# A change to a kernel

A Trainium2 kernel in Tile. Each change is traced through the code before it is run; then its result is given, and at the end why.

## The inputs

From the reference program:

~~~python
D_MODEL = 2048
BATCH = 1
SEQ = 256
DEPTH = 2
DEC_BATCH = 8
DEC_SEQ = 4
PAST_LEN = 2048
PAGE_SIZE = 128
N_MIXERS = 2
N_CONV_LAYERS = (DEPTH + 1) // 2
N_SSM_LAYERS = DEPTH // 2
N_META = 16
D_CONV = D_MODEL
CONV_WIDTH = 3
SSM_GROUP_WIDTH = 16
SSM_GROUPS = D_MODEL // SSM_GROUP_WIDTH
SSM_STATE = 64
D_FF = 4 * D_MODEL
NORM_EPS = 1e-6
kernel_name = "hybrid_shortconv_s5_decoder_step"
~~~

The reference program's inputs, by name, type and shape:

~~~text
x_prompt: float32 [1, 256, 2048]
x_sample: float32 [8, 4, 2048]
state_conv: float32 [1, 8, 2, 2048]
state_ssm_re: float32 [1, 8, 128, 64]
state_ssm_im: float32 [1, 8, 128, 64]
meta_tokens: float32 [16, 2048]
norm_mixer: float32 [2, 2048]
norm_mlp: float32 [2, 2048]
norm_final: float32 [2048]
conv_w_in: float32 [1, 2048, 6144]
conv_w: float32 [1, 3, 2048]
conv_w_out: float32 [1, 2048, 2048]
ssm_lambda_re: float32 [1, 128, 64]
ssm_lambda_im: float32 [1, 128, 64]
ssm_log_step: float32 [1, 128]
ssm_b_re: float32 [1, 128, 64, 16]
ssm_b_im: float32 [1, 128, 64, 16]
ssm_c_re: float32 [1, 128, 16, 64]
ssm_c_im: float32 [1, 128, 16, 64]
ssm_d: float32 [1, 2048]
ssm_glu_w_a: float32 [1, 2048, 2048]
ssm_glu_w_b: float32 [1, 2048, 2048]
mlp_w_up: float32 [2, 2048, 8192]
mlp_w_down: float32 [2, 8192, 2048]
~~~

## The kernel

This version passes the check below. Parts that the changes do not touch are left out, as marked.

~~~python
import math
from contextlib import ExitStack
import concourse.bass as bass
import concourse.tile as tile
from concourse import mybir
from concourse.masks import make_identity
F32 = mybir.dt.float32
F32R = mybir.dt.float32r
I32 = mybir.dt.int32
AF = mybir.ActivationFunctionType
ALU = mybir.AluOpType
PSUM = bass.MemoryType.PSUM
DRAM = bass.MemoryType.DRAM
P = 128
D = 2048
DFF = 8192
NT = D // P
NK = 76
NP = 68
NS = 8
NM = 4
NL = NK - NM
N0 = 4 * NK
N1 = 4 * NL
EPS = 1e-6
LOOK = 2
NRAW = 4
PARTS = (6, 10)
NPHASE1 = 4
class WeightStream:
    def __init__(self, nc, pool, slots):
        self.nc, self.pool, self.slots = nc, pool, slots
        self.raw, self.split = {}, {}
        self.idx = 0
        self.ndma = 0
        self.nprep = 0
    def dma_to(self, n):
        while self.ndma < min(n, len(self.slots)):
            r = self.pool.tile([P, 2, 512], F32, tag="raw", name="raw", bufs=NRAW)
            self.nc.sync.dma_start(out=r, in_=self.slots[self.ndma][0])
            self.raw[self.ndma] = r
            self.ndma += 1
    def prep_to(self, n):
        while self.nprep < min(n, len(self.slots)):
            i = self.nprep
            self.dma_to(i + 1)
            r = self.raw.pop(i)
            hi = self.pool.tile([P, 2, 512], F32R, tag="whi", name="whi", bufs=3)
            lo = self.pool.tile([P, 2, 512], F32R, tag="wlo", name="wlo", bufs=3)
            self.nc.scalar.activation(out=hi, in_=r, func=AF.Copy)
            eng = self.nc.gpsimd if self.slots[i][1] == "pool" else self.nc.vector
            eng.tensor_tensor(out=lo, in0=r, in1=hi.bitcast(F32), op=ALU.subtract)
            self.split[i] = (hi, lo)
            self.nprep += 1
    def take(self):
        i = self.idx
        self.prep_to(i + LOOK + 1)
        self.dma_to(i + LOOK + 1 + NRAW)
        self.idx += 1
        return self.split.pop(i)
def build(ctx, tc, I, O, dbg=None):
    nc = tc.nc
    V, S, G, T = nc.vector, nc.scalar, nc.gpsimd, nc.tensor
    cp = ctx.enter_context(tc.tile_pool(name="cp", bufs=1))
    wp = ctx.enter_context(tc.tile_pool(name="wp", bufs=1))
    rp = ctx.enter_context(tc.tile_pool(name="rp", bufs=1))
    tp = ctx.enter_context(tc.tile_pool(name="tp", bufs=2))
    pp = ctx.enter_context(tc.tile_pool(name="pp", bufs=1, space=PSUM))
    dp = ctx.enter_context(tc.tile_pool(name="dp", bufs=1, space=DRAM))
    ctx.enter_context(tc.manual_schedule())
    def psum():
        return pp.tile([P, 512], F32, tag="ps", name="ps", bufs=7)
    def psum1():
        return pp.tile([P, 512], F32, tag="px", name="px", bufs=1)
    slots = []
    def wslot(w, k0, c0, eng="dve"):
        slots.append((w[k0 * P:(k0 + 2) * P, c0:c0 + 512].rearrange("(t p) c -> p t c", p=P), eng))
    def wgroup(w, kts, c0, eng="dve"):
        for k0 in range(kts[0], kts[-1] + 1, 2):
            wslot(w, k0, c0, eng)
    KALL = list(range(NT))
    K1 = list(range(PARTS[0]))
    K2 = list(range(PARTS[0], NT))
    def wmlp(l):
        up, down = I["mlp_w_up"][l], I["mlp_w_down"][l]
        for f in range(9):
            if f < 8:
                for mg in range(2):
                    wgroup(up, KALL, f * 1024 + mg * 512)
            if f > 0:
                for mg in range(4):
                    wgroup(down, list(range((f - 1) * 8, f * 8)), mg * 512)
# ... lines 93 to 107 left out
    W = WeightStream(nc, wp, slots)
    tasks = []
    bg = []
    heavy = [True]
    def later(fn, delay=1, front=False):
        if front:
            i = 0
            while i < len(tasks) and tasks[i][2]:
                i += 1
            tasks.insert(i, (W.idx + delay, fn, True))
        else:
            tasks.append((W.idx + delay, fn, False))
    pend = []
    def run_pend():
        p = pend[:]
        pend.clear()
        for f in reversed(p):
            f()
    def pop_tasks(n):
        run_pend()
        if tasks and tasks[0][2] and tasks[0][0] <= W.idx:
            tasks.pop(0)[1]()
            if heavy[0]:
                return
        k = 0
        i = 0
        while i < len(tasks) and k < n:
            if not tasks[i][2] and tasks[i][0] <= W.idx:
                tasks.pop(i)[1]()
                k += 1
            else:
                i += 1
    def flush():
        while tasks or pend:
            run_pend()
            if tasks:
                tasks.pop(0)[1]()
    def group(kts, rhs, n, rate=1, fast=False):
        ps = [psum() for _ in range(4)]
        def mm(m, kk, si, hi, lo):
            xh, xl = rhs(kts[si + kk])
            o = ps[m][:, :n]
            wh, wl = hi[:, kk, m * P:(m + 1) * P], lo[:, kk, m * P:(m + 1) * P]
            T.matmul(out=o, lhsT=wh, rhs=xh, start=si == 0 and kk == 0, stop=False)
            T.matmul(out=o, lhsT=wh, rhs=xl, start=False, stop=False)
            T.matmul(out=o, lhsT=wl, rhs=xh, start=False, stop=si + 2 >= len(kts) and kk == 1)
        for si in range(0, len(kts), 2):
            while si == 0 and len(tasks) > 3 and tasks[3][2]:
                tasks.pop(0)[1]()
            hi, lo = W.take()
            if si + 2 >= len(kts):
                order = [(m, kk) for m in range(4) for kk in range(2)]
            else:
                order = [(m, kk) for kk in range(2) for m in range(4 if si else 3)]
                if si == 0:
                    order += [(3, 0), (3, 1)]
            for m, kk in order[:4]:
                mm(m, kk, si, hi, lo)
            pop_tasks(rate)
            for m, kk in order[4:]:
                mm(m, kk, si, hi, lo)
            if len(tasks) > 5 or fast:
                pop_tasks(rate)
            else:
                run_pend()
            if bg:
                f = bg.pop(0)
                if f is not None:
                    f()
        return ps
    ident = cp.tile([P, P], F32, name="ident")
    ones = cp.tile([P, P], F32, name="ones")
    pv = cp.tile([P, P], F32, name="pv")
    a4 = cp.tile([P, 4, 64], F32, name="a4")
    h = cp.tile([P, NT, N0], F32, name="h")
    acc = cp.tile([P, N0], F32, name="acc")
    rstd = cp.tile([P, N0], F32, name="rstd")
    rstd2 = cp.tile([P, N0], F32, name="rstd2")
    one1 = cp.tile([P, 1], F32, name="one1")
    MIX, MLP, FIN, CONV = 0, 32, 64, 80
    def pcol(base, t):
        return pv[:, base + t:base + t + 1]
    V.memset(one1, 1.0)
    V.memset(ones, 1.0)
    make_identity(nc, ident)
    wc = tp.tile([P, 1], F32, tag="warm", name="wc")
    S.activation(out=wc, in_=one1, func=AF.Sqrt)
    xin = rp.tile([P, 2 * 8 * N0], F32, tag="HID", name="xin", bufs=2)
    xin2 = rp.tile([P, 2 * 8 * N0], F32, tag="HID", name="xin2", bufs=2)
    xc = [xin[:, 0:4096].rearrange("p (j c) -> p j c", j=4), xin2[:, 0:4096].rearrange("p (j c) -> p j c", j=4)]
    big = rp.tile([P, 12000], F32, tag="BIG", name="big")
    vyr = rp.tile([P, 2112], F32, tag="VYR", name="vyr")
    past = big[:, 6400:6656].rearrange("p (t r) -> p t r", t=NT)
    ncv = big[:, 6656:6944].rearrange("p (t r) -> p t r", t=NT)
    meta = I["meta_tokens"].rearrange("(k j) d -> k j d", j=4)
    xpr = I["x_prompt"][0].rearrange("(k j) d -> k j d", j=4)
    xsm = I["x_sample"]
    prow = xin[:, 4096:4096 + P]
    prow2 = xin[:, 4096 + P:4096 + 2 * P]
    def load_xp(c, n):
        nc.sync.dma_start(out=xc[c // 1024][NM:NP, :, c % 1024:c % 1024 + n], in_=xpr[:, :, c:c + n])
    load_xp(0, 256)
    nc.sync.dma_start(out=prow[0:32], in_=I["norm_mixer"].rearrange("l (t p) -> (l t) p", p=P))
    W.dma_to(1)
    load_xp(256, 256)
    load_xp(512, 512)
    W.dma_to(2)
    load_xp(1024, 512)
    W.dma_to(3)
    load_xp(1536, 512)
    W.dma_to(NRAW)
    for hf in range(2):
        G.dma_start(out=xc[hf][0:NM], in_=meta[:, :, hf * 1024:hf * 1024 + 1024])
        G.dma_start(out=xc[hf][NP:NK], in_=xsm[:, :, hf * 1024:hf * 1024 + 1024])
    G.dma_start(out=prow2[0:32], in_=I["norm_mlp"].rearrange("l (t p) -> (l t) p", p=P))
    G.dma_start(out=prow2[32:48], in_=I["norm_final"].rearrange("(t p) -> t p", p=P))
    G.dma_start(out=prow2[48:96], in_=I["conv_w"][0].rearrange("w (t p) -> (w t) p", p=P))
    scv = big[:16, 4096:4096 + D]
    for b in range(2):
        G.dma_start(out=scv[b * NS:(b + 1) * NS, :], in_=I["state_conv"][0][:, b, :])
    def cols(ap, n):
        v = ap.rearrange("p (j k) -> p j k", j=4)
        return v[:, :, v.shape[2] - n // 4:]
    def square_acc(t, n, eng=None):
        hv, av = cols(h[:, t, :], n), cols(acc[:, :n], n)
        if t == 0:
            S.activation(out=av, in_=hv, func=AF.Square)
            return
        sq = tp.tile([P, N0], F32, tag="sq", name="sq")
        S.activation(out=cols(sq[:, :n], n), in_=hv, func=AF.Square)
        pend.append(lambda: (eng or V).tensor_tensor(out=acc[:, :n], in0=acc[:, :n], in1=sq[:, :n], op=ALU.add))
    def norm_tile(x, t, n, base, eng=None):
        square_acc(t, n, eng)
        hv = cols(h[:, t, :], n)
        xh, xl = cols(x[:, 0, t, :n], n), cols(x[:, 1, t, :n], n)
        g = pcol(base, t)
        S.activation(out=xh, in_=hv, func=AF.Copy, scale=g)
        pend.append(lambda: V.scalar_tensor_tensor(out=xl, in0=hv, scalar=g, in1=xh.bitcast(F32),
                                                   op0=ALU.mult, op1=ALU.subtract))
    def rsqrt_from(ps, s, y, out, then=None):
        V.tensor_scalar(out=s, in0=ps, scalar1=1.0 / D, scalar2=EPS, op0=ALU.mult, op1=ALU.add)
        S.activation(out=out, in_=s, func=AF.Sqrt)
        def rest():
            V.reciprocal(out=y, in_=out)
            V.tensor_tensor(out=out, in0=y, in1=y, op=ALU.mult)
            V.scalar_tensor_tensor(out=out, in0=out, scalar=-0.5, in1=s, op0=ALU.mult, op1=ALU.mult)
            V.scalar_tensor_tensor(out=out, in0=out, scalar=1.5, in1=y, op0=ALU.add, op1=ALU.mult)
            if then is not None:
                then()
        pend.append(rest)
    def make_rstd(n, then=None):
        ps = psum1()
        T.matmul(out=ps[:, :n], lhsT=ones, rhs=acc[:, :n], start=True, stop=True)
        s = tp.tile([P, N0], F32, tag="sq", name="ns")
        y = tp.tile([P, N0], F32, tag="sq", name="ny")
        rsqrt_from(ps[:, :n], s[:, :n], y[:, :n], rstd[:, :n], then)
    xs = rp.tile([P, 2, NT, N0], F32R, tag="XS", name="xs")
    def params():
        ps = psum1()
        T.transpose(out=ps[:, :32], in_=prow[:32], identity=ident[:32, :32])
        V.tensor_copy(out=pv[:, :32], in_=ps[:, :32])
    def params2():
        ps = psum1()
        T.transpose(out=ps[:, :96], in_=prow2[:96], identity=ident[:96, :96])
        pend.append(lambda: V.tensor_copy(out=pv[:, 32:], in_=ps[:, :96]))
    def load_x(t, ps):
        for j in range(4):
            T.transpose(out=ps[:, j * NK:(j + 1) * NK],
                        in_=xc[t // 8][:NK, j, (t % 8) * P:(t % 8 + 1) * P], identity=ident[:NK, :NK])
        def copy():
            V.tensor_copy(out=h[:, t, :], in_=ps[:, :N0])
            norm_tile(xs, t, N0, MIX, G)
        pend.append(copy)
    for t in range(2):
        load_x(t, psum())
    params()
    run_pend()
    W.prep_to(1)
    for t in range(2, 6):
        load_x(t, psum())
        run_pend()
    W.prep_to(2)
    for t in range(6, 8):
        load_x(t, psum())
        run_pend()
    for t in range(8, NT):
        later(lambda t=t: load_x(t, psum1()), 1)
    later(params2, 7)
    def load_past():
        ps = psum1()
        for t in range(NT):
            T.transpose(out=ps[:, t * 16:(t + 1) * 16], in_=scv[:, t * P:(t + 1) * P], identity=ident[:16, :16])
        pend.append(lambda: V.tensor_copy(out=past, in_=ps[:, :256].rearrange("p (t r) -> p t r", t=NT)))
    def rstd_conv():
        make_rstd(N0, lambda: V.tensor_tensor(out=rstd2, in0=rstd, in1=rstd, op=ALU.mult))
    d_wk = dp.tile([2, 64, P, 64], F32, name="d_wk")
    d_c = dp.tile([2, 64, P, 16], F32, name="d_c")
    d_m1 = dp.tile([NT, 2, 64, 4, 2, 64], F32, name="d_m1")
    d_m2 = dp.tile([NT, 2, 64, 4, 2, 64], F32, name="d_m2")
    d_t = dp.tile([4, 16, P, 4, 16], F32, name="d_t")
    def prep_tasks():
        L = []
        st = {}
        LOG2E = 1.4426950408889634
        LN2H, LN2L = 0.693359375, -2.12194440e-4
        MAGIC = 12582912.0
        TWO_PI_A, TWO_PI_B = 6.28125, 1.9340515136718750e-3
        TWO_PI_C = 2 * math.pi - TWO_PI_A - TWO_PI_B
        EXPC = [1.0 / math.factorial(k) for k in range(9)]
        def nat(i, n=64):
            return st["vy"][:, i * 64:i * 64 + n]
        def t_alloc():
            st["vy"] = rp.tile([P, 2112], F32, tag="VYR", name="nat")
            st["big"] = rp.tile([P, 12000], F32, tag="BIG", name="prep")
            bg_ = st["big"]
            G.dma_start(out=nat(0), in_=I["ssm_lambda_re"][0])
            G.dma_start(out=nat(1), in_=I["ssm_lambda_im"][0])
            G.dma_start(out=nat(2, 1), in_=I["ssm_log_step"].rearrange("o g -> g o"))
            G.dma_start(out=nat(30, 16), in_=I["ssm_d"][0].rearrange("(g c) -> g c", c=16))
            G.dma_start(out=bg_[:, 0:1024], in_=I["ssm_b_re"][0].rearrange("g p c -> g (p c)"))
            G.dma_start(out=bg_[:, 1024:2048], in_=I["ssm_b_im"][0].rearrange("g p c -> g (p c)"))
        L.append(t_alloc)
        L += [None] * 3
        def vexp(x, out, ta, tb, tcc):
            V.tensor_scalar(out=ta, in0=x, scalar1=-87.0, scalar2=88.0, op0=ALU.max, op1=ALU.min)
            V.tensor_scalar(out=tb, in0=ta, scalar1=LOG2E, scalar2=MAGIC, op0=ALU.mult, op1=ALU.add)
            V.tensor_scalar(out=tb, in0=tb, scalar1=-MAGIC, scalar2=None, op0=ALU.add)
            V.scalar_tensor_tensor(out=ta, in0=tb, scalar=-LN2H, in1=ta, op0=ALU.mult, op1=ALU.add)
            V.scalar_tensor_tensor(out=ta, in0=tb, scalar=-LN2L, in1=ta, op0=ALU.mult, op1=ALU.add)
            V.tensor_scalar(out=tcc, in0=ta, scalar1=EXPC[8], scalar2=None, op0=ALU.mult)
            for k in range(7, 0, -1):
                V.scalar_tensor_tensor(out=tcc, in0=tcc, scalar=EXPC[k], in1=ta, op0=ALU.add, op1=ALU.mult)
            V.tensor_scalar(out=tcc, in0=tcc, scalar1=1.0, scalar2=None, op0=ALU.add)
            V.tensor_scalar(out=tb.bitcast(I32), in0=tb, scalar1=127.0, scalar2=8388608.0, op0=ALU.add, op1=ALU.mult)
            V.tensor_tensor(out=out, in0=tcc, in1=tb, op=ALU.mult)
        def t_exp():
            vexp(nat(2, 1), nat(3, 1), nat(4, 1), nat(5, 1), nat(6, 1))
            V.tensor_scalar(out=nat(7), in0=nat(0), scalar1=nat(3, 1), scalar2=None, op0=ALU.mult)
            vexp(nat(7), nat(24), nat(4), nat(5), nat(6))
        def t_trig():
# ... lines 348 to 354 left out
            V.tensor_scalar(out=r, in0=r, scalar1=-3.1415925, scalar2=3.1415925, op0=ALU.max, op1=ALU.min)
            S.activation(out=nat(25), in_=r, func=AF.Sin)
            V.scalar_tensor_tensor(out=n_, in0=r, scalar=-1.0, in1=r, op0=ALU.mult, op1=ALU.max)
            V.tensor_scalar(out=n_, in0=n_, scalar1=-1.0, scalar2=math.pi / 2, op0=ALU.mult, op1=ALU.add)
            S.activation(out=nat(26), in_=n_, func=AF.Sin)
        def cmul(o, a, b):
            t = nat(4)
            G.tensor_tensor(out=nat(o), in0=nat(a), in1=nat(b), op=ALU.mult)
            G.tensor_tensor(out=t, in0=nat(a + 1), in1=nat(b + 1), op=ALU.mult)
            G.tensor_tensor(out=nat(o), in0=nat(o), in1=t, op=ALU.subtract)
            G.tensor_tensor(out=nat(o + 1), in0=nat(a), in1=nat(b + 1), op=ALU.mult)
            G.tensor_tensor(out=t, in0=nat(a + 1), in1=nat(b), op=ALU.mult)
            G.tensor_tensor(out=nat(o + 1), in0=nat(o + 1), in1=t, op=ALU.add)
        def t_abar():
# ... lines 369 to 381 left out
            V.tensor_tensor(out=nat(7), in0=nr, in1=li, op=ALU.mult)
            V.tensor_tensor(out=nat(6), in0=nat(6), in1=nat(7), op=ALU.subtract)
            V.tensor_tensor(out=nat(17), in0=nat(6), in1=nat(27), op=ALU.mult)
        def t_pow():
            cmul(10, 8, 8)
            cmul(12, 10, 8)
            cmul(14, 10, 10)
            for n in range(1, 4):
                cmul(16 + 2 * n, 14 + 2 * n, 8)
        def t_a4():
            ps = psum1()
            for ri in range(2):
                T.transpose(out=ps[:64, ri * P:(ri + 1) * P], in_=nat(14 + ri), identity=ident)
            T.transpose(out=ps[:16, 256:256 + P], in_=nat(30, 16), identity=ident)
            V.tensor_copy(out=nat(28, P)[:16], in_=ps[:16, 256:256 + P])
            for g2 in range(2):
                sl = slice(g2 * 64, g2 * 64 + 64)
                re = ps[:64, 0:P].rearrange("p (q g) -> p q g", g=2)[:, :, g2]
                im = ps[:64, P:2 * P].rearrange("p (q g) -> p q g", g=2)[:, :, g2]
# ... lines 401 to 405 left out
        def t_w(ri, tau):
            bg_ = st["big"]
            b = [bg_[:, x * 1024:(x + 1) * 1024].rearrange("g (p c) -> g p c", c=16) for x in range(2)]
            tmp = bg_[:, 2048:3072].rearrange("g (p c) -> g p c", c=16)
            wb = bg_[:, 3072:7168].rearrange("g (p t c) -> g p t c", t=4, c=16)
            e = [nat(16 + 2 * tau + x).unsqueeze(2).to_broadcast([P, 64, 16]) for x in range(2)]
            o = wb[:, :, tau, :]
            G.tensor_tensor(out=o, in0=b[ri], in1=e[0], op=ALU.mult)
            G.tensor_tensor(out=tmp, in0=b[1 - ri], in1=e[1], op=ALU.mult)
            G.tensor_tensor(out=o, in0=o, in1=tmp, op=ALU.subtract if ri == 0 else ALU.add)
        def t_wm(ri, tau):
            bg_ = st["big"]
            wb = bg_[:, 3072:7168].rearrange("g (p t c) -> g p t c", t=4, c=16)
            mb = bg_[:, 7168:11264].rearrange("g (j c p) -> g j c p", j=4, c=16)
            S.activation(out=mb[:, 3 - tau], in_=wb[:, :, tau, :].rearrange("g p c -> g c p"), func=AF.Copy)
        def t_wout(ri):
            bg_ = st["big"]
            G.dma_start(out=d_wk[ri].rearrange("p g x -> g p x"),
                        in_=bg_[:, 3072:7168].rearrange("g (p x) -> g p x", p=64))
        def t_m1out(ri, a):
            for g in (2 * a, 2 * a + 1):
                G.dma_start(out=d_m1[:, g % 2, :, g // 2, ri, :],
                            in_=st["big"][g::8, 7168:11264].rearrange("t (x p) -> t x p", p=64))
        for ri in range(2):
            for tau in range(4):
                L.append(lambda ri=ri, tau=tau: t_w(ri, tau))
                L += [None, None]
            L += [None]
            for tau in range(4):
                L.append(lambda ri=ri, tau=tau: t_wm(ri, tau))
            L += [None, lambda ri=ri: t_wout(ri)]
            L += [lambda ri=ri, a=a: t_m1out(ri, a) for a in range(4)]
            L += [None] * 6
        def t_cload():
            bg_ = st["big"] = rp.tile([P, 12000], F32, tag="BIG", name="prep2")
            G.dma_start(out=bg_[:, 0:1024], in_=I["ssm_c_re"][0].rearrange("g c p -> g (c p)"))
            G.dma_start(out=bg_[:, 1024:2048], in_=I["ssm_c_im"][0].rearrange("g c p -> g (c p)"))
        def t_cneg():
            bg_ = st["big"]
            G.tensor_scalar(out=bg_[:, 1024:2048], in0=bg_[:, 1024:2048], scalar1=-1.0, scalar2=None, op0=ALU.mult)
        L.extend([t_cload, None, None, None, t_cneg])
        def cbuf(ri, hf):
            off = 4096 + ((ri * 2 + hf) % 2) * 2560
            return st["big"][:, off:off + 2560].rearrange("g (p i c) -> g p i c", p=32, i=5)
        def t_m2(ri, hf, i):
            bg_ = st["big"]
            ps_ = slice(hf * 32, hf * 32 + 32)
            c = [bg_[:, x * 1024:(x + 1) * 1024].rearrange("g (c p) -> g p c", c=16)[:, ps_, :] for x in range(2)]
            o = cbuf(ri, hf)[:, :, i, :]
            if i == 0:
                G.tensor_copy(out=o, in_=c[ri])
                return
            tmp = bg_[:, 2048:2560].rearrange("g (p c) -> g p c", c=16)
            a = [nat(8 + 2 * (i - 1) + x)[:, ps_].unsqueeze(2).to_broadcast([P, 32, 16]) for x in range(2)]
            G.tensor_tensor(out=o, in0=c[ri], in1=a[0], op=ALU.mult)
            G.tensor_tensor(out=tmp, in0=c[1 - ri], in1=a[1], op=ALU.mult)
            G.tensor_tensor(out=o, in0=o, in1=tmp, op=ALU.add if ri == 0 else ALU.subtract)
        def t_m2out(ri, hf, a):
            cb = cbuf(ri, hf)
            ps_ = slice(hf * 32, hf * 32 + 32)
            if a == 0:
                G.dma_start(out=d_c[ri].rearrange("p g x -> g p x")[:, ps_, :], in_=cb[:, :, 0, :])
            for g in (2 * a, 2 * a + 1):
                G.dma_start(out=d_m2[:, g % 2, ps_, g // 2, ri, :],
                            in_=cb[g::8, :, 1:5, :].rearrange("t p i c -> t p (i c)"))
        for ri in range(2):
            for hf in range(2):
                for i in range(5):
                    L.append(lambda ri=ri, hf=hf, i=i: t_m2(ri, hf, i))
                    L.append(None)
                for a in range(4):
                    L.append(lambda ri=ri, hf=hf, a=a: t_m2out(ri, hf, a))
        L += [None] * 4
        def t_kalloc():
            st["big"] = rp.tile([P, 12000], F32, tag="BIG", name="prep3")
            G.memset(st["big"][:, 7168:11264], 0.0)
            G.dma_start(out=d_t.rearrange("j c (a g) i e -> (j c a) (g i e)", a=2), in_=st["big"][:, 7168:11264])
        def kld(c):
            off = (c % 2) * 2560
            b = st["big"]
            return (b[:, off:off + 2048].rearrange("r (g x) -> r g x", g=32),
                    b[:, off + 2048:off + 2560].rearrange("r (g x) -> r g x", g=32))
        def t_kload(c):
            wl, cl = kld(c)
            gs = slice(c * 32, c * 32 + 32)
            G.dma_start(out=wl, in_=d_wk.rearrange("r p g x -> (r p) g x")[:, gs, :])
            G.dma_start(out=cl, in_=d_c.rearrange("r p g x -> (r p) g x")[:, gs, :])
        def ks():
            return st["big"][:64, 5120:7168].rearrange("r (g e) -> r g e", e=16)
        def t_kmm(c, part):
            wl, cl = kld(c)
            if part == 0:
                st["kps"] = psum1()
            ps = st["kps"]
            for g in range(part * 8, part * 8 + 8):
                T.matmul(out=ps[:64, g * 16:(g + 1) * 16], lhsT=wl[:, g, :], rhs=cl[:, g, :], start=True, stop=True)
            if part == 3:
                S.activation(out=ks()[:, c * 32:(c + 1) * 32, :], in_=ps[:64, :512].rearrange("r (g e) -> r g e", e=16),
                             func=AF.Copy)
        def t_d():
            tmp = st["big"][:16, 0:2048].rearrange("r (g e) -> r g e", e=16)
            G.tensor_tensor(out=tmp, in0=ident[:16, :16].unsqueeze(1).to_broadcast([16, P, 16]),
                            in1=nat(28, P)[:16].unsqueeze(2).to_broadcast([16, P, 16]), op=ALU.mult)
            G.tensor_tensor(out=ks()[:16], in0=ks()[:16], in1=tmp, op=ALU.add)
        def t_tout(tau, j):
            G.dma_start(out=d_t[j, :, :, j + tau, :], in_=ks()[tau * 16:(tau + 1) * 16])
        L.append(t_kalloc)
        L += [lambda: t_kload(0), lambda: t_kload(1)]
        L += [None] * 12
        for c in range(4):
            for part in range(4):
                L.append(lambda c=c, part=part: t_kmm(c, part))
            if c < 2:
                L.append(lambda c=c: t_kload(c + 2))
            L += [None] * 8
        L += [t_d, None]
        for tau in range(4):
            for j in range(4 - tau):
                L += [lambda tau=tau, j=j: t_tout(tau, j), None]
        return L
    ct = [big[:, i * 304:(i + 1) * 304] for i in range(4)]
    vx = [big[:, 1216 + i * 456:1216 + (i + 1) * 456].rearrange("p (b k) -> p b k", b=6) for i in range(4)]
    z = [None, None]
    def rhs_of(x):
        return lambda kt: (x[:, 0, kt, :], x[:, 1, kt, :])
    def rhs_hid(b):
        return lambda kt: (b[kt // 8][:, 0, kt % 8, :], b[kt // 8][:, 1, kt % 8, :])
    def split(src, dh, dl):
        S.activation(out=dh, in_=src, func=AF.Copy)
        pend.append(lambda: V.tensor_tensor(out=dl, in0=src, in1=dh.bitcast(F32), op=ALU.subtract))
    def ev_c(i, ps):
        V.tensor_tensor(out=ct[i], in0=ps[:, :N0], in1=rstd2, op=ALU.mult)
    def ev_h(t, i, ps):
        v = vx[i]
        V.tensor_tensor(out=v[:, 2:6, :].rearrange("p b k -> p (b k)"), in0=ps[:, :N0], in1=ct[i], op=ALU.mult)
        G.tensor_copy(out=v[:, 0:2, 1:NP], in_=v[:, 4:6, 0:NP - 1])
        G.memset(v[:, 0:2, 0:1], 0.0)
        G.tensor_copy(out=v[:, 0:2, NP:NK], in_=past[:, t, :].rearrange("p (b s) -> p b s", b=2))
        G.tensor_copy(out=ncv[:, t, :].rearrange("p (b k) -> p b k", b=2), in_=v[:, 4:6, NP - 1:NK])
    def ev_b(t, i, ps):
        v = vx[i].rearrange("p b k -> p (b k)")
        c1 = tp.tile([P, N0], F32, tag="ea", name="c1")
        S.activation(out=c1, in_=v[:, 0:N0], func=AF.Copy, scale=pcol(CONV, t))
        b = tp.tile([P, N0], F32, tag="eb", name="b")
        V.tensor_tensor(out=b, in0=ps[:, :N0], in1=rstd, op=ALU.mult)
        V.scalar_tensor_tensor(out=c1, in0=v[:, NK:NK + N0], scalar=pcol(CONV + 16, t), in1=c1,
                               op0=ALU.mult, op1=ALU.add)
        V.scalar_tensor_tensor(out=c1, in0=v[:, 2 * NK:2 * NK + N0], scalar=pcol(CONV + 32, t), in1=c1,
                               op0=ALU.mult, op1=ALU.add)
        V.tensor_tensor(out=c1, in0=b, in1=c1, op=ALU.mult)
        zt = z[t // 8]
        split(c1, zt[:, 0, t % 8, :], zt[:, 1, t % 8, :])
    for mg in range(4):
        for part in range(3):
            if mg == 0 and part == 0:
                later(rstd_conv, 7)
            ps = group(KALL, rhs_of(xs), N0, fast=mg == 0 and part == 0)
            if mg % 2 == 0 and part == 2:
                z[mg // 2] = rp.tile([P, 2, 8, N0], F32R, tag="HID", name="z", bufs=2)
            for i in range(4):
                t = mg * 4 + i
                if part == 0:
                    later(lambda i=i, p=ps[i]: ev_c(i, p), front=True)
                    if mg == 0 and i == 3:
                        later(load_past)
                elif part == 1:
                    later(lambda t=t, i=i, p=ps[i]: ev_h(t, i, p), front=True)
                else:
                    later(lambda t=t, i=i, p=ps[i]: ev_b(t, i, p), front=True)
    def h_add(t, ps, n):
        hv = cols(h[:, t, :], n)
        V.tensor_tensor(out=hv, in0=hv, in1=cols(ps[:, :n], n), op=ALU.add)
    cvt = [None]
    def conv_state_out(c):
        if c == 0:
            cvt[0] = rp.tile([P, 2112], F32, tag="VYR", name="cvt")
        cv = cvt[0]
        ps = psum1()
        for t in range(4):
            T.transpose(out=ps[:18, t * P:(t + 1) * P], in_=ncv[:, c * 4 + t, :], identity=ident)
        def ev():
            S.activation(out=cv[:18, c * 512:(c + 1) * 512], in_=ps[:18, :512], func=AF.Copy)
            if c == 3:
                for b in range(2):
                    G.dma_start(out=O[2][0, 0, b:b + 1, :], in_=cv[b * 9:b * 9 + 1, :D])
                    G.dma_start(out=O[5][0, :, b, :], in_=cv[b * 9 + 1:b * 9 + 9, :D])
        pend.append(ev)
    xs_mlp = rp.tile([P, 2, NT, N0], F32R, tag="XS", name="xs_m0")
    def ev_out(x, t, ps, n, base):
        h_add(t, ps, n)
        norm_tile(x, t, n, base)
    for mg in range(4):
        ps = group(KALL, rhs_hid(z), N0)
        for i in range(4):
            later(lambda t=mg * 4 + i, p=ps[i]: ev_out(xs_mlp, t, p, N0, MLP), front=True)
        if mg == 0:
            for c in range(4):
                later(lambda c=c: conv_state_out(c))
        if mg == 2:
            bg.extend(prep_tasks())
    if dbg and dbg.get("stage") == 1:
        flush()
        nc.sync.dma_start(out=dbg["h"], in_=h)
        return
    def ev_up(hb, i, ps, n):
        zt = tp.tile([P, N0], F32, tag="ea", name="zt")
        V.tensor_tensor(out=zt[:, :n], in0=ps[:, :n], in1=rstd[:, :n], op=ALU.mult)
        at = tp.tile([P, N0], F32, tag="eb", name="at")
        V.scalar_tensor_tensor(out=at[:, :n], in0=zt[:, :n], scalar=0.0, in1=zt[:, :n], op0=ALU.max, op1=ALU.mult)
        split(at[:, :n], hb[:, 0, i, :n], hb[:, 1, i, :n])
    def mlp(x, n, base, last_ev):
        later(lambda: make_rstd(n), 5)
        hb = [None] * 8
        for f in range(9):
            if f < 8:
                hb[f] = rp.tile([P, 2, 8, N0], F32R, tag="HID", name="hid", bufs=2)
                for mg in range(2):
                    ps = group(KALL, lambda kt: (x()[:, 0, kt, :n], x()[:, 1, kt, :n]), n)
                    for i in range(4):
                        later(lambda b=hb[f], k=mg * 4 + i, p=ps[i]: ev_up(b, k, p, n), front=True)
            if f > 0:
                b = hb[f - 1]
                for mg in range(4):
                    ps = group(range(8), lambda kt: (b[:, 0, kt, :n], b[:, 1, kt, :n]), n)
                    for i in range(4):
                        t = mg * 4 + i
                        later(lambda t=t, p=ps[i]: h_add(t, p, n), front=True)
                    if f == 8:
                        for i in range(4):
# ... lines 635 to 637 left out
    SPLIT = 12
    def ssm_alloc():
        xr = ssm["xr"] = rp.tile([P, 2 * NT * N0], F32, tag="XS", name="ssm_xr")
        ssm["U"] = xr[:, 0:64 * NK].rearrange("p (q k) -> p q k", q=64)
        vy = rp.tile([P, 2112], F32, tag="VYR", name="vy")
        ssm["vy"] = [vy[:NK, i * 512:(i + 1) * 512] for i in range(4)]
        ssm["nvy"] = 0
        b = rp.tile([P, 12000], F32, tag="BIG", name="ssm_big")
# ... lines 646 to 666 left out
        tb = rp.tile([P, 2 * 8 * N0], F32, tag="HID", name="ssm_tb", bufs=2)
# ... lines 668 to 676 left out
    def ssm_h0(ri):
        ps = psum1()
        for a in range(4):
            T.transpose(out=ps[:, a * P:(a + 1) * P], in_=ssm["h0"][:, ri, a, :], identity=ident)
        pv_ = ps[:, :512].rearrange("p (s q) -> p s q", s=NS)
        for pi in range(2):
            q0 = 0 if pi == 0 else PARTS[0] * 4
            V.tensor_copy(out=ssm["SH"][pi][:, NP:NK, ri, :], in_=pv_[:, :, q0:q0 + PARTS[pi] * 4])
    def vy_next():
        v = ssm["vy"][ssm["nvy"] % 4]
        ssm["nvy"] += 1
        return v
    def st_a(t, psum=psum):
        x1 = tp.tile([P, N0], F32, tag="ea", name="x1")
        if t < SPLIT:
            S.activation(out=x1, in_=h[:, t, :], func=AF.Copy, scale=pcol(MIX + 16, t))
        else:
            G.tensor_scalar(out=x1, in0=h[:, t, :], scalar1=pcol(MIX + 16, t), scalar2=None, op0=ALU.mult)
        ps = psum()
        for j in range(4):
            T.transpose(out=ps[:NK, j * P:(j + 1) * P], in_=x1[:, j * NK:(j + 1) * NK], identity=ident)
# ... lines 698 to 701 left out
        if t % 2 and t < SPLIT:
            pend.append(lambda: V.tensor_copy(out=dst, in_=src))
        else:
            pend.append(lambda: S.activation(out=dst, in_=src, func=AF.Copy))
    def st_b(t, psum=psum):
        v = ssm.pop(("v", t))
        ps = psum()
        for q in range(4):
            T.transpose(out=ps[:, q * NK:(q + 1) * NK], in_=v[:, q * P:(q + 1) * P], identity=ident[:NK, :NK])
        dst = ssm["U"][:, t * 4:t * 4 + 4, :]
        src = ps[:, :N0].rearrange("p (q k) -> p q k", q=4)
        if t % 2:
            pend.append(lambda: S.activation(out=dst, in_=src, func=AF.Copy))
        else:
            pend.append(lambda: V.tensor_copy(out=dst, in_=src))
    HALF = (slice(0, 64), slice(64, 128))
    def load_m1(t):
        for g2, g in enumerate(HALF):
            nc.sync.dma_start(out=ssm["m1"][t % 5][g, :, g], in_=d_m1[t, g2].rearrange("x q r p -> x (q r) p"))
    def load_m2(t):
        for g2, g in enumerate(HALF):
            nc.sync.dma_start(out=ssm["m2"][t % 2][g, :, g], in_=d_m2[t, g2].rearrange("x q r p -> x (q r) p"))
    def load_t(t):
        for g2, g in enumerate(HALF):
            nc.sync.dma_start(out=ssm["tt"][t % 6][g, :, g],
                              in_=d_t.rearrange("j c g i e -> (j c) g (i e)")[:, t * 8 + g2:t * 8 + 8:2, :])
    def part_of(t):
        return (0, t) if t < PARTS[0] else (1, t - PARTS[0])
    def st_m1(t):
        m = ssm["m1"][t % 5]
        pi, tl = part_of(t)
        sh = ssm["SH"][pi]
        for qq in range(2):
            ps = psum()
            for n in range(4):
                T.matmul(out=ps[:, n * NK:(n + 1) * NK], lhsT=m[:, qq * 4 + n, :],
                         rhs=ssm["U"][:, t * 4 + qq * 2 + n // 2, :], start=True, stop=True)
            pr = ps[:, :N0].rearrange("p (q r k) -> p q r k", q=2, r=2)
            q0 = tl * 4 + qq * 2
            d1 = sh[:, 1:NP, :, q0:q0 + 2].rearrange("p s r q -> p q r s")
            d2 = sh[:, NK:85, :, q0:q0 + 2].rearrange("p s r q -> p q r s")
            if pi == 0 and qq == 1:
                V.tensor_copy(out=d1, in_=pr[:, :, :, 0:NP - 1])
                V.tensor_copy(out=d2, in_=pr[:, :, :, NP - 1:NK])
            else:
                S.activation(out=d1, in_=pr[:, :, :, 0:NP - 1], func=AF.Copy)
                S.activation(out=d2, in_=pr[:, :, :, NP - 1:NK], func=AF.Copy)
        if t + 5 < NT:
            load_m1(t + 5)
    def powers(n):
        pr, pi_ = ssm["pw"]
        t1 = ssm["st"][0][:, 0:64]
        for o, x, y, op in ((pr, pr, pi_, ALU.subtract), (pi_, pi_, pr, ALU.add)):
            G.tensor_tensor(out=o[:, n, :], in0=x[:, n - 1, :], in1=pr[:, 0, :], op=ALU.mult)
            G.tensor_tensor(out=t1, in0=y[:, n - 1, :], in1=pi_[:, 0, :], op=ALU.mult)
            G.tensor_tensor(out=o[:, n, :], in0=o[:, n, :], in1=t1, op=op)
    def qrange(pi):
        q0 = 0 if pi == 0 else PARTS[0] * 4
        return q0, PARTS[pi] * 4
    NBK, LBK = 4, 17
    def st_scan(pi):
        sh = ssm["SH"][pi]
        q0, nq = qrange(pi)
        bv = sh[:, 0:NP].rearrange("p (b s) r q -> p b s r q", b=NBK)
        cnt = [0]
        def tmp(nb):
            i = cnt[0] % 6
            cnt[0] += 1
            return tmp2[:, i * 320:i * 320 + nb * 2 * nq].rearrange("p (b r q) -> p b r q", b=nb, r=2)
        def coef(k, nb):
            return a4[:, 2 * k:2 * k + 2, q0:q0 + nq].unsqueeze(1).to_broadcast([P, nb, 2, nq])
        def step(items):
            us = []
            for prev, dst, nb in items:
                u, tr = tmp(nb), tmp(nb)
                V.tensor_tensor(out=u, in0=coef(1, nb), in1=prev[:, :, ::-1, :], op=ALU.mult)
                V.tensor_tensor(out=tr, in0=coef(0, nb), in1=prev, op=ALU.mult)
                us.append((u, tr, dst))
            for u, tr, dst in us:
                V.tensor_tensor(out=dst, in0=dst, in1=u, op=ALU.add)
            for u, tr, dst in us:
                V.tensor_tensor(out=dst, in0=dst, in1=tr, op=ALU.add)
# ... lines 784 to 787 left out
        def carry(c, dst):
            t = tmp2[:, 1280:1280 + 4 * nq].rearrange("p (a q) -> p a q", a=4)
            e, f = pr[:, LBK - 1], pi_[:, LBK - 1]
            V.tensor_tensor(out=t[:, 0], in0=f, in1=c[:, 1], op=ALU.mult)
            V.tensor_tensor(out=t[:, 1], in0=f, in1=c[:, 0], op=ALU.mult)
            V.tensor_tensor(out=t[:, 2], in0=e, in1=c[:, 0], op=ALU.mult)
            V.tensor_tensor(out=t[:, 3], in0=e, in1=c[:, 1], op=ALU.mult)
            V.tensor_tensor(out=dst[:, 0], in0=dst[:, 0], in1=t[:, 0], op=ALU.subtract)
            V.tensor_tensor(out=dst[:, 1], in0=dst[:, 1], in1=t[:, 1], op=ALU.add)
            V.tensor_tensor(out=dst, in0=dst, in1=t[:, 2:4], op=ALU.add)
# ... lines 798 to 804 left out
        for b in range(1, NBK):
# ... lines 806 to 812 left out
            V.tensor_tensor(out=hi_, in0=hi_, in1=t3, op=ALU.add)
            V.tensor_tensor(out=hr, in0=hr, in1=t2, op=ALU.subtract)
            V.tensor_tensor(out=hi_, in0=hi_, in1=t1, op=ALU.add)
    def st_scan_samples(pi):
        sh = ssm["SH"][pi]
        q0, nq = qrange(pi)
        x, y = (s_[:, 0:NS * nq].rearrange("p (s q) -> p s q", s=NS) for s_ in ssm["st"])
        dst, src = sh[:, NK + 1:NK + 1 + NS], sh[:, NP:NK]
        ar, ai = (a4[:, k, q0:q0 + nq].unsqueeze(1).to_broadcast([P, NS, nq]) for k in (0, 3))
        for ri in range(2):
            d = dst[:, :, ri]
            G.tensor_tensor(out=x, in0=ar, in1=src[:, :, ri], op=ALU.mult)
            G.tensor_tensor(out=y, in0=ai, in1=src[:, :, 1 - ri], op=ALU.mult)
            G.tensor_tensor(out=x, in0=x, in1=y, op=ALU.subtract if ri == 0 else ALU.add)
            G.tensor_tensor(out=d, in0=d, in1=x, op=ALU.add)
    def st_t(t):
        ps = ssm[("y", t)] = psum()
        for ql in range(4):
            T.matmul(out=ps[:NK, ql * P:(ql + 1) * P], lhsT=ssm["U"][:, t * 4 + ql, :], rhs=ssm["tt"][t % 6][:, ql, :],
                     start=ql == 0, stop=False)
        if t + 6 < NT:
            load_t(t + 6)
    def st_y(t):
        pi, tl = part_of(t)
        ps = ssm.pop(("y", t))
        for n in range(8):
            T.matmul(out=ps[:NK, n // 2 * P:(n // 2 + 1) * P], lhsT=ssm["SH"][pi][:, 0:NK, n % 2, tl * 4 + n // 2],
                     rhs=ssm["m2"][t % 2][:, n, :], start=False, stop=n == 7)
        if t + 2 < NT:
            load_m2(t + 2)
        y = ssm[("yt", t)] = vy_next()
        S.activation(out=y.rearrange("k (i g c) -> k g i c", i=4, g=8),
                     in_=ps[:NK, :512].rearrange("k (g i c) -> k g i c", g=8, i=4), func=AF.Copy)
    def g_at(t):
        p0 = PARTS[0]
        if t < p0:
            return gh[0][:, t, :], gh[0][:, p0 + t, :]
        n = NT - 2 * p0
        hi = gh[1][:, t - p0, :]
        return hi, (gh[0][:, p0 + t, :] if t < p0 + n else gh[1][:, t, :])
    def st_c(t):
        y = ssm.pop(("yt", t)).rearrange("k (i x) -> k i x", i=4)
        ps = psum()
        for i in range(4):
            T.transpose(out=ps[:, i * NK:(i + 1) * NK], in_=y[:, i, :],
                        identity=ident[:NK, :NK])
        gt = tp.tile([P, N0], F32, tag="eb", name="gt")
        S.activation(out=gt[:, :N1].rearrange("p (i k) -> p i k", i=4),
                     in_=ps[:, :N0].rearrange("p (i k) -> p i k", i=4)[:, :, NM:], func=AF.Gelu_apprx_tanh)
        gt_hi, gt_lo = g_at(t)
        S.activation(out=gt_hi, in_=gt[:, :N1], func=AF.Copy)
        G.tensor_tensor(out=gt_lo, in0=gt[:, :N1], in1=gt_hi.bitcast(F32), op=ALU.subtract)
    def warm_sqrt():
        w = tp.tile([P, 1], F32, tag="warm", name="warm")
        S.activation(out=w, in_=one1, func=AF.Sqrt)
    alloc_done = [False]
    def ssm_pre(t):
        def sa():
            if not alloc_done[0]:
                ssm_alloc()
                later(lambda: ssm_h0(0), 3)
                later(lambda: ssm_h0(1), 4)
                for n in range(1, LBK):
                    powers(n)
                alloc_done[0] = True
            square_acc(t, N0)
            if t < SPLIT:
                st_a(t, psum1)
            if t == 11:
                warm_sqrt()
        if t < SPLIT:
            later(sa, 1)
            later(lambda: st_b(t, psum1), 2)
        else:
            later(sa, 1)
    heavy[0] = False
    mlp(lambda: xs_mlp, N0, MLP, ssm_pre)
    assert not bg
    flush()
    if dbg and dbg.get("stage") == 2:
        nc.sync.dma_start(out=dbg["h"], in_=h)
        return
    for t in range(SPLIT, NT):
        st_a(t)
        if t == SPLIT + 1:
            run_pend()
    ps = psum()
    accv = acc.rearrange("p (j k) -> p j k", j=4)
    for j in range(4):
        T.matmul(out=ps[:, :NK], lhsT=ssm["sel"][:, j, :], rhs=accv[:, j, :], start=j == 0, stop=j == 3)
    rT = rstd2[:, :NK]
    rsqrt_from(ps[:, :NK], rstd2[:, NK:2 * NK], rstd2[:, 2 * NK:3 * NK], rT)
    run_pend()
    for t in range(SPLIT, NT):
        st_b(t)
    run_pend()
    tmp2 = ssm["tmp"]
    gh[0] = rp.tile([P, NT, N1], F32R, tag="HID", name="g0", bufs=2)
    def scale_u(t):
        u = ssm["U"][:, t * 4:t * 4 + 4, :]
        V.tensor_tensor(out=u, in0=u, in1=rT.unsqueeze(1).to_broadcast([P, 4, NK]), op=ALU.mult)
# ... lines 914 to 930 left out
    for t in range(5):
        st_t(t)
    def y_run(ts):
        ts = list(ts)
        for n, t in enumerate(ts):
            if ("y", t) not in ssm:
                st_t(t)
            st_y(t)
            if n > 0:
                st_c(ts[n - 1])
        st_c(ts[-1])
    y_run(TP1)
    part = ssm["part"]
    fin = ssm["fin"]
    def fin_copy(pi):
        q0, nq = qrange(pi)
        G.tensor_copy(out=fin[0].rearrange("p (s r q) -> p s r q", s=9, r=2)[:, :, :, q0:q0 + nq],
                      in_=ssm["SH"][pi][:, NK:85])
    fin_copy(0)
    def rhs_g(kt):
        return g_at(kt)
    for gi in range(NPHASE1):
        ps = group(K1, rhs_g, N1, 0)
# ... lines 954 to 956 left out
    gh[1] = rp.tile([P, NT, N1], F32R, tag="HID", name="g1", bufs=2)
    y_run(TP2)
    def fin_tr(a):
        ps = psum1()
        n = 4 if a < 2 else 1
        for s in range(n):
            T.transpose(out=ps[:, s * P:(s + 1) * P], in_=fin[0][:, (a * 4 + s) * P:(a * 4 + s + 1) * P], identity=ident)
        S.activation(out=fin[1][:, a * 512:a * 512 + n * P], in_=ps[:, :n * P], func=AF.Copy)
        if a == 2:
            fv = fin[1].rearrange("r (s x) -> r s x", s=9)
            for ri in range(2):
                rows = slice(ri * 64, ri * 64 + 64)
                G.dma_start(out=O[3 + ri][0, 0].rearrange("(q g) p -> q (g p)", g=2), in_=fv[rows, 0, :])
                G.dma_start(out=O[6 + ri][0].rearrange("s (q g) p -> q s (g p)", g=2), in_=fv[rows, 1:9, :])
    fin_copy(1)
    for a in range(3):
        later(lambda a=a: fin_tr(a), 4 + a)
    xs_l1 = [None]
    held = []
    def ev_gb(mg, i, ps, pt):
        sg = ssm["sg"][(mg % 2) * 4 + i]
        src = ps[:, :N1]
        if pt is not None:
            V.tensor_tensor(out=pt, in0=pt, in1=src, op=ALU.add)
            src = pt
        S.activation(out=sg, in_=src, func=AF.Sigmoid)
    def ev_ga(mg, i, ps, pt):
        t = mg * 4 + i
        sg = ssm["sg"][(mg % 2) * 4 + i]
        src = ps[:, :N1]
        if pt is not None:
            V.tensor_tensor(out=pt, in0=pt, in1=src, op=ALU.add)
            src = pt
        V.tensor_tensor(out=sg, in0=sg, in1=src, op=ALU.mult)
        hv = cols(h[:, t, :], N1)
        V.tensor_tensor(out=hv, in0=hv, in1=cols(sg, N1), op=ALU.add)
        (held if hold[0] else tasks).append((W.idx, lambda: norm_l1(t), False))
    def norm_l1(t):
        if xs_l1[0] is None:
            xs_l1[0] = rp.tile([P, 2, NT, N0], F32R, tag="XS", name="xs_m1")
        norm_tile(xs_l1[0], t, N1, MLP + 16)
# ... lines 998 to 1002 left out
        ps = group(K2 if gi < NPHASE1 else KALL, rhs_g, N1)
# ... lines 1004 to 1010 left out
    def fin_ev(t):
        def fe():
            if "xf" not in fb:
                fb["xf"] = rp.tile([P, 2 * NT * N0], F32, tag="XS", name="xf")
                fb["out"] = rp.tile([P, 12000], F32, tag="BIG", name="yout")
            square_acc(t, N1)
            S.activation(out=cols(fb["xf"][:, t * N1:(t + 1) * N1], N1), in_=cols(h[:, t, :], N1), func=AF.Copy,
                         scale=pcol(FIN, t))
        later(fe)
# ... lines 1020 to 1026 left out
        T.matmul(out=psr[:NL, j:j + 1], lhsT=accv[:, j, :], rhs=one1, start=True, stop=True)
# ... lines 1028 to 1043 left out
        cs = slice(mg * 512, mg * 512 + 512)
        nc.sync.dma_start(out=yp[:, :, cs], in_=ov[0:64, :, cs])
        S.dma_start(out=O[1][:, :, cs], in_=ov[64:72, :, cs])
_INS = ["x_prompt", "x_sample", "state_conv", "state_ssm_re", "state_ssm_im", "meta_tokens",
# ... lines 1048 to 1050 left out
_OUTS = [(1, 256, D), (8, 4, D), (1, 1, 2, D), (1, 1, 128, 64), (1, 1, 128, 64),
         (1, 8, 2, D), (1, 8, 128, 64), (1, 8, 128, 64)]
def kernel(**inputs):
# ... lines 1054 to 1058 left out
    for n in _INS:
        a = np.ascontiguousarray(inputs[n])
        arrays[f"in_{n}"] = a
        ins[n] = nc.dram_tensor(f"in_{n}", a.shape, mybir.dt.from_np(a.dtype), kind="ExternalInput").ap()
    for i, s in enumerate(_OUTS):
        outs.append(nc.dram_tensor(f"out_{i}", s, F32, kind="ExternalOutput").ap())
# ... lines 1065 to 1069 left out
~~~

## The check

Each version is built for the chip and then run in the instruction-level simulator with its race detector on. The run must end, and the outputs must be finite and agree with the reference within bounds. A version can fail by a data race, a semaphore race, a deadlock, NaN or inf, wrong values, a read of memory that it has not written, or a refusal by the build. The simulator fills memory that was never written with NaN and refuses most reads of bytes that still belong to an earlier tile. Tile gives a tile its slot at its first write; tiles of one tag take their slots in the order in which the code first writes them, while other ready work may be reordered; a deadlock over slots is found when the kernel is built.

## Change 1, to the kernel above

~~~diff
--- before.py
+++ after.py
@@ -190,6 +190,10 @@
     V.memset(one1, 1.0)
     V.memset(ones, 1.0)
     make_identity(nc, ident)
+    G.memset(acc, 0.0)
+    wps = psum1()
+    for _ in range(4):
+        T.matmul(out=wps[:, :P], lhsT=ones, rhs=ones, start=True, stop=True)
     wc = tp.tile([P, 1], F32, tag="warm", name="wc")
     S.activation(out=wc, in_=one1, func=AF.Sqrt)
     xin = rp.tile([P, 2 * 8 * N0], F32, tag="HID", name="xin", bufs=2)
@@ -207,6 +211,8 @@
     def load_xp(c, n):
         nc.sync.dma_start(out=xc[c // 1024][NM:NP, :, c % 1024:c % 1024 + n], in_=xpr[:, :, c:c + n])
     load_xp(0, 256)
+    S.dma_start(out=xc[0][0:NM, :, 0:256], in_=meta[:, :, 0:256])
+    S.dma_start(out=xc[0][NP:NK, :, 0:256], in_=xsm[:, :, 0:256])
     nc.sync.dma_start(out=prow[0:32], in_=I["norm_mixer"].rearrange("l (t p) -> (l t) p", p=P))
     W.dma_to(1)
     load_xp(256, 256)
@@ -217,8 +223,10 @@
     load_xp(1536, 512)
     W.dma_to(NRAW)
     for hf in range(2):
-        G.dma_start(out=xc[hf][0:NM], in_=meta[:, :, hf * 1024:hf * 1024 + 1024])
-        G.dma_start(out=xc[hf][NP:NK], in_=xsm[:, :, hf * 1024:hf * 1024 + 1024])
+        c0 = 256 if hf == 0 else 0
+        cs = slice(hf * 1024 + c0, hf * 1024 + 1024)
+        G.dma_start(out=xc[hf][0:NM, :, c0:], in_=meta[:, :, cs])
+        G.dma_start(out=xc[hf][NP:NK, :, c0:], in_=xsm[:, :, cs])
     G.dma_start(out=prow2[0:32], in_=I["norm_mlp"].rearrange("l (t p) -> (l t) p", p=P))
     G.dma_start(out=prow2[32:48], in_=I["norm_final"].rearrange("(t p) -> t p", p=P))
     G.dma_start(out=prow2[48:96], in_=I["conv_w"][0].rearrange("w (t p) -> (w t) p", p=P))
@@ -228,22 +236,23 @@
     def cols(ap, n):
         v = ap.rearrange("p (j k) -> p j k", j=4)
         return v[:, :, v.shape[2] - n // 4:]
-    def square_acc(t, n, eng=None):
+    def square_acc(t, n, eng=None, first=None):
         hv, av = cols(h[:, t, :], n), cols(acc[:, :n], n)
-        if t == 0:
+        if t == 0 if first is None else first:
             S.activation(out=av, in_=hv, func=AF.Square)
             return
         sq = tp.tile([P, N0], F32, tag="sq", name="sq")
         S.activation(out=cols(sq[:, :n], n), in_=hv, func=AF.Square)
         pend.append(lambda: (eng or V).tensor_tensor(out=acc[:, :n], in0=acc[:, :n], in1=sq[:, :n], op=ALU.add))
+    def scale_hi(x, t, n, base):
+        S.activation(out=cols(x[:, 0, t, :n], n), in_=cols(h[:, t, :], n), func=AF.Copy, scale=pcol(base, t))
+    def scale_lo(x, t, n, base):
+        V.scalar_tensor_tensor(out=cols(x[:, 1, t, :n], n), in0=cols(h[:, t, :], n), scalar=pcol(base, t),
+                               in1=cols(x[:, 0, t, :n], n).bitcast(F32), op0=ALU.mult, op1=ALU.subtract)
     def norm_tile(x, t, n, base, eng=None):
         square_acc(t, n, eng)
-        hv = cols(h[:, t, :], n)
-        xh, xl = cols(x[:, 0, t, :n], n), cols(x[:, 1, t, :n], n)
-        g = pcol(base, t)
-        S.activation(out=xh, in_=hv, func=AF.Copy, scale=g)
-        pend.append(lambda: V.scalar_tensor_tensor(out=xl, in0=hv, scalar=g, in1=xh.bitcast(F32),
-                                                   op0=ALU.mult, op1=ALU.subtract))
+        scale_hi(x, t, n, base)
+        pend.append(lambda: scale_lo(x, t, n, base))
     def rsqrt_from(ps, s, y, out, then=None):
         V.tensor_scalar(out=s, in0=ps, scalar1=1.0 / D, scalar2=EPS, op0=ALU.mult, op1=ALU.add)
         S.activation(out=out, in_=s, func=AF.Sqrt)
@@ -274,25 +283,40 @@
         for j in range(4):
             T.transpose(out=ps[:, j * NK:(j + 1) * NK],
                         in_=xc[t // 8][:NK, j, (t % 8) * P:(t % 8 + 1) * P], identity=ident[:NK, :NK])
-        def copy():
-            V.tensor_copy(out=h[:, t, :], in_=ps[:, :N0])
-            norm_tile(xs, t, N0, MIX, G)
-        pend.append(copy)
-    for t in range(2):
-        load_x(t, psum())
+        return ps
+    def load_cp(t, ps):
+        V.tensor_copy(out=h[:, t, :], in_=ps[:, :N0])
+        scale_hi(xs, t, N0, MIX)
+    def load_tile(t):
+        ps = load_x(t, psum1())
+        def cp():
+            load_cp(t, ps)
+            square_acc(t, N0, G, False)
+            pend.append(lambda: scale_lo(xs, t, N0, MIX))
+        pend.append(cp)
+    p8 = [load_x(0, psum())]
     params()
-    run_pend()
-    W.prep_to(1)
-    for t in range(2, 6):
-        load_x(t, psum())
-        run_pend()
+    load_cp(0, p8[0])
+    for t in range(1, 4):
+        p8.append(load_x(t, psum()))
+        load_cp(t, p8[t])
+        if t == 1:
+            W.prep_to(1)
+        scale_lo(xs, t - 1, N0, MIX)
+    scale_lo(xs, 3, N0, MIX)
     W.prep_to(2)
-    for t in range(6, 8):
-        load_x(t, psum())
-        run_pend()
+    for t in range(4, 8):
+        p8.append(load_x(t, psum()))
+    load_cp(4, p8[4])
+    def lo_of(*ts):
+        pend.append(lambda: [scale_lo(xs, t, N0, MIX) for t in ts])
+    later(lambda: (load_cp(5, p8[5]), lo_of(4, 5)))
+    later(lambda: (load_cp(6, p8[6]), load_cp(7, p8[7]), lo_of(6, 7)))
     for t in range(8, NT):
-        later(lambda t=t: load_x(t, psum1()), 1)
-    later(params2, 7)
+        later(lambda t=t: load_tile(t))
+    for t in range(8):
+        later(lambda t=t: square_acc(t, N0, G, False))
+    later(params2)
     def load_past():
         ps = psum1()
         for t in range(NT):
~~~

### Trace

1. Hunks, in order.
 - Setup: `G.memset(acc, 0.0)`, plus a tile from `psum1()` (tag "px", one bank) that receives four `T.matmul` writes of `ones` by `ones`, columns 0:128.
 - Loads: two `S.dma_start` into `xc[0]`, partitions 0:4 and 68:76, columns 0:256.
 - Loads: the Pool DMAs for `hf` 0 now start at column 256 and those for `hf` 1 at 0.
 - `square_acc` gains `first`; `norm_tile` is cut into `scale_hi` and `scale_lo`.
 - `load_x` returns its bank; `load_cp`, `load_tile`, `p8` and `lo_of` are new. Tiles 0..7 use tag "ps" (7 banks), tiles 8..15 tag "px". Eight square tasks are new, and `params2` drops from delay 7 to delay 1.

2. Warm-up matmuls. `ones` is filled by `V.memset(ones, 1.0)` above them. The output [128,128] fp32 takes 512 of the bank's 2048 bytes. Each matmul has start and stop, so nothing accumulates. The next "px" tile is the one in `params()`; its writer is also TensorE, and `wps` has no reader that could hold the bank. Closed.

3. DMA coverage of `xc`. For `xc[0]`, partitions 0:4 get columns 0:256 from the Scalar queue and 256:1024 from Pool (`cs` = 256:1024, destination `c0:` on the 1024-wide view). Partitions 68:76 are the same. For `xc[1]`, `c0` = 0 and `cs` = 1024:2048, so the whole width is covered. `load_xp` fills partitions 4:68. The pieces are disjoint and together cover what tiles 0..15 transpose. Tiles 0 and 1 (columns 0:256) depend only on the first pieces. Closed.

4. `square_acc` parsing. `if t == 0 if first is None else first:` reads as `(t == 0) if first is None else first`. Later callers pass no `first` and keep the overwrite at t = 0. The new callers pass False for all sixteen tiles, so all add into `acc`, whose base is the Pool memset to 0.0 over the full [128,304]. The adds run on G, as tensor_tensor over SBUF operands, which is legal. Closed.

5. Are `pv` columns written before `scale_hi` reads them? `p8 = [load_x(0, psum())]`, then `params()` with `V.tensor_copy(out=pv[:, :32], ...)`, then `load_cp(0, p8[0])`. `pcol(MIX, t)` is column t, below 32. Closed by that order.

6. PSUM tag "ps": eight `p8` tiles in seven banks.
 - Tiles 0..6 take the seven banks. Tile 7 needs one back, and `load_cp(0)` came before it. Tile 4 is copied after `load_x(7)`.
 - The first group asks for four more. The banks of 1, 2, 3 and 4 have all been copied by then. Tiles 5, 6 and 7 hold the other three. 3 + 4 = 7, so no wait is circular.
 - Group 1 needs four banks while group 0's four are live. Tiles 5..7 are freed by the first two tasks, giving three free. The fourth must come from an eviction of group 0, which the `while` at si == 0 issues first. Bank count closes.

7. First group, tasks by hand. `W.idx` is 0 when they are queued, so delay 1 means due at 1.
 - Queue: [cp5], [cp6,cp7], load_tile 8..15 (8 entries), square 0..7 (8 entries), params2: 19 entries. `later(rstd_conv, 7)` is then appended as entry 20, due at 7.
 - `group(KALL, ..., fast=True)` has 8 trips (si = 0,2,...,14), each with two `pop_tasks(1)`: 16 pops.
 - si=0: matmuls read xs 0,1. First pop: `load_cp(5)`, with lo 4,5 pending. Second: lo 4,5 run, then `load_cp(6)`, `load_cp(7)`.
 - si=2: reads 2,3 (`scale_lo(xs, 3, ...)` already issued). First pop: lo 6,7, then load_tile(8). Second: cp8, then load_tile(9).
 - si=4: reads 4,5. `run_pend` goes in reverse: cp9, lo8, add8; load_tile(10). Then cp10, lo9; load_tile(11).
 - si=6: reads 6,7. cp11, lo10, load 12; cp12, lo11, load 13.
 - si=8: reads 8,9, both complete. Loads 14 and 15 are issued here.
 - si=10: reads 10,11; cp15 and lo14, square 0; then lo15, square 1.
 - si=12: reads 12,13; squares 2 and 3. si=14: reads 14,15; squares 4 and 5.
 Every xs tile is written before its reader. The single "px" bank is always copied by `run_pend` before the next `load_tile` transposes. Closed for xs.

8. What is left after group 0? Pops used: 2 + 8 + 6 = 16. Still queued: square 6, square 7, params2, rstd_conv. `pop_tasks` scans from the front and takes the first due non-front entry, so `rstd_conv`, though due at `W.idx` = 7, is never reached with `n` = 1. Before the change the queue was load_x 8..15, params2, rstd_conv: ten entries. The last two became due at idx 7 (si=12), and its two pops ran params2 and rstd_conv, so it was issued before the group ended.

9. Does anything need `rstd_conv` before those leftovers run? After group 0 the part 0 loop does `later(lambda i=i, p=ps[i]: ev_c(i, p), front=True)` for i = 0..3, then `later(load_past)`. The insertion puts the four at the head:
 [ev_c0, ev_c1, ev_c2, ev_c3, sq6, sq7, params2, rstd_conv, load_past].
 Group 1 at si=0 runs `while si == 0 and len(tasks) > 3 and tasks[3][2]: tasks.pop(0)[1]()`. `tasks[3]` is ev_c3 with the front flag True, so ev_c0 is called at once. The next test sees sq6 at position 3 and stops.

10. ev_c0 is `V.tensor_tensor(out=ct[i], in0=ps[:, :N0], in1=rstd2, op=ALU.mult)`. Who has written `rstd2`? It is the `cp` tile declared with no memset. The first writer in program order is the `then` lambda in `rstd_conv`: `V.tensor_tensor(out=rstd2, in0=rstd, in1=rstd, op=ALU.mult)`. That has not been issued. Tile by itself makes no dependency on a write that comes later in the program, so the multiply reads 304 never-written fp32 per partition, and `rstd2` has not had its first write and so has no slot.

11. Could a later pop rescue it? ev_c1..3 follow on the next pops. With `heavy[0]` True, a due front task is popped and `pop_tasks` returns before reaching any non-front task. All four precede `rstd_conv`. ev_c0 is unconditional Python order and depends on no timing.

12. Other places. `params2` writes pv[:, 32:], whose first readers are the conv scales in `ev_b`, well after. `load_past` moves later in the queue; its first reader is `ev_h`, after group 1. With the queue longer, group 1 still has eight trips with up to two pops each, four going to ev_c, and the rest reach load_past. Only `rstd2` is late. `kernel` and the other partly omitted functions do not touch this order.

13. Weighing. DMA coverage, the seven PSUM banks, and the order of xs writes all hold. The 19 entries ahead of `rstd_conv` against 16 pops do not. The forecast is that the first failure is the read of `rstd2` before any write, certain on every schedule. NaN downstream would be the same fault seen later, so a never-written read ranks first.

Verdict before the run: it reads memory that it has not written, or goes out of bounds (chance of passing: 3 in 100).

### Result

The version read memory that it had not written, or went out of bounds.

~~~text
RuntimeError: Attempt to read data for sbuf tensor rstd2_81 (id: 13) accessed memory that's uninitialized
~~~

## Trying a fix

Steps 8 to 11 found this fault: `rstd2_81` is the `rstd2` that `ev_c` multiplies by before the write in the `then` of `rstd_conv`. The repair must issue both `rstd_conv` and its pended remainder before any `ev_c`; `flush()` after the first group does that.

~~~diff
--- before.py
+++ after.py
@@ -585,4 +585,6 @@
                 later(rstd_conv, 7)
             ps = group(KALL, rhs_of(xs), N0, fast=mg == 0 and part == 0)
+            if mg == 0 and part == 0:
+                flush()
             if mg % 2 == 0 and part == 2:
                 z[mg // 2] = rp.tile([P, 2, 8, N0], F32R, tag="HID", name="z", bufs=2)
~~~

`flush()` runs squares 6 and 7, `params2` and `rstd_conv` in order, with `run_pend` between them and after the last. Thus `acc` is complete and `rstd2` written before `ev_c0` is queued. The single "px" bank is copied before `rstd_conv` takes it, and at most two "sq" tiles are live. Group 1 then starts with `ev_c` 0 to 3 and `load_past`, as before the change. A hidden second fault is the remaining risk. Chance of passing: 93 in 100.

The patched version passed the check.

The run confirms that draining the queue before the first `ev_c` suffices for the check; the patched version was not run on a chip. The patch cures the fault and keeps all of change 1. It gives up spreading the leftover tasks between the matmuls of group 1, and issues `params2` earlier than its readers need. Fewer tasks ahead of `rstd_conv`, so that it comes by the fifteenth pop, would be another place to mend.

## Why change 1 failed

The deciding rule is the order of issue: Tile's tracking of accesses, as the program is traced, by itself makes a read wait only for a write already issued before it. The original kernel was protected by having nine tasks ahead of the producer, few enough for group 0 to run it and its pended part.

A chip would be harmed: by the code, `ct[i]` would be computed from whatever bytes were there (not run).

The trace in hindsight. The real cause was reached. Steps 8 to 10 decided it, and their numbers recount correctly.

Step 12 is false in one count: "up to two pops each, four going to ev_c". The `while` takes the first `ev_c`, so three go to `pop_tasks`. The second pop of a trip also stops once five tasks remain, so `rstd_conv` would come only at si = 10 of group 1; `load_past` at si = 12 still precedes `ev_h`.

The failing run confirms the late write of `rstd2`. It does not test that later order of `params2` and `load_past`; in the patched version `params2` runs before group 1. No deciding step rested on left-out lines.

To carry over. When a change adds tasks to a queue drained a fixed number per trip, count the tasks ahead of each producer against the pops available, and check which front-inserted consumer is issued before the leftovers.
